# A change to a kernel

A Trainium2 kernel in raw Bass for eight cores. Each change is traced through the code before it is run; then its result is given, and at the end why.

## The inputs

From the reference program:

~~~python
D_MODEL = 1024
BATCH = 8
SEQ = 2048
DEPTH = 1
DEC_BATCH = 128
DEC_SEQ = 1
GLA_HEADS = 4
GLA_DK = 128
GLA_DV = 256
GLA_RANK = 16
GLA_TAU = 16.0
HGRN_HEADS = 8
HGRN_EXPAND = 128
HGRN_DV = 128
CHUNK = 64
DEEPNORM_ALPHA = (2.0 * DEPTH) ** 0.25
DEEPNORM_BETA = (8.0 * DEPTH) ** -0.25
NORM_EPS = 1e-5
GLA_K = GLA_HEADS * GLA_DK
GLA_V = GLA_HEADS * GLA_DV
HGRN_K = HGRN_HEADS * HGRN_EXPAND
HGRN_V = HGRN_HEADS * HGRN_DV
SPLITS = (GLA_K, GLA_K, GLA_V, GLA_V, GLA_RANK, HGRN_K, HGRN_K, HGRN_V, HGRN_V, D_MODEL, D_MODEL)
IN_DIM = int(sum(SPLITS))
SPLIT_POINTS = [int(s) for s in np.cumsum(SPLITS)[:-1]]
def setup_inputs(seed: int = 0) -> dict:
    key = jax.random.key(seed)
    ks = jax.random.split(key, 16)
    f32 = jnp.float32
    nrm = lambda k, shape, s: (jax.random.normal(k, shape, f32) * s)
    return {
        "x_prompt": nrm(ks[0], (BATCH, SEQ, D_MODEL), 1.0),
        "x_sample": nrm(ks[1], (DEC_BATCH, DEC_SEQ, D_MODEL), 1.0),
        "state_gla": nrm(ks[2], (DEPTH, DEC_BATCH, GLA_HEADS, GLA_DK, GLA_DV), 1.0),
        "state_hgrn": nrm(ks[3], (DEPTH, DEC_BATCH, HGRN_HEADS, HGRN_EXPAND, HGRN_DV), 0.5),
        "w_in": nrm(ks[4], (DEPTH, D_MODEL, IN_DIM), D_MODEL ** -0.5),
        "w_gate_lr": nrm(ks[5], (DEPTH, GLA_RANK, GLA_K), GLA_RANK ** -0.5),
        "b_gate_lr": nrm(ks[6], (DEPTH, GLA_K), 0.1),
        "gla_norm_g": 1.0 + nrm(ks[7], (DEPTH, GLA_HEADS, GLA_DV), 0.02),
        "w_br_gla": nrm(ks[8], (DEPTH, GLA_V, D_MODEL), DEEPNORM_BETA * GLA_V ** -0.5),
        "hgrn_lb_param": nrm(ks[9], (DEPTH + 1, HGRN_K), 0.1),
        "hgrn_norm_g": 1.0 + nrm(ks[10], (DEPTH, HGRN_HEADS, HGRN_DV), 0.02),
        "w_br_hgrn": nrm(ks[11], (DEPTH, HGRN_V, D_MODEL), DEEPNORM_BETA * HGRN_V ** -0.5),
        "w_out": nrm(ks[12], (DEPTH, D_MODEL, D_MODEL), DEEPNORM_BETA * D_MODEL ** -0.5),
        "ln_g": 1.0 + nrm(ks[13], (DEPTH, D_MODEL), 0.02),
        "ln_b": nrm(ks[14], (DEPTH, D_MODEL), 0.02),
    }
~~~

## The kernel

This version passes the check below. Parts that the changes do not touch are left out, as marked.

~~~python
import numpy as np
import concourse.bass as bass
import concourse.mybir as mybir
from concourse.bass_utils import run_bass_kernel_spmd
F32 = mybir.dt.float32
BF16 = mybir.dt.bfloat16
AF = mybir.ActivationFunctionType
ALU = mybir.AluOpType
NCORES = 8
D = 1024
T = 2048
NS = 16
TT = T + NS
NBLK = 4
BLK = 512
# ... lines 16 to 24 left out
QSC = 128.0 ** -0.5
# ... lines 26 to 31 left out
    def up(self, *tag, by=1):
        self.n += by
        self.events[tag] = self.n
        return by
    def at(self, *tag):
        return 1 if self.known is None else self.known[tag]
# ... lines 38 to 40 left out
        self.gla = self.u < 4
        self.nh = 1 if self.gla else 2
# ... lines 43 to 51 left out
    def i(self, h):
        return self.s % 2 if self.gla else h
# ... lines 54 to 60 left out
    def alloc(self, name, shape, dtype):
        size = 2 if dtype == BF16 else 4
        for s in shape[1:]:
            size *= s
        size = (size + 63) // 64 * 64
        assert self.cur + size <= self.top, (name, self.cur, size, self.top)
        t = self.nc.alloc_sbuf_tensor_at(name, list(shape), dtype, offset=self.cur)
        self.cur += size
        return t
def build_program(known):
# ... lines 71 to 91 left out
    R = nc.alloc_psum_tensor("R", [128, 2048], F32)
    O = nc.alloc_psum_tensor("O", [128, 1024], F32)
    X = nc.alloc_psum_tensor("X", [128, 1024], F32)
    sb = SBAlloc(nc)
# ... lines 96 to 99 left out
    ident_b = sb.alloc("identb", [128, 128], BF16)
    U4 = sb.alloc("U4", [128, 4, 128], BF16)
# ... lines 102 to 113 left out
    one_t = sb.alloc("one_t", [128, 1], F32)
    eps2 = sb.alloc("eps2", [128, 1], F32)
    warm = sb.alloc("warm", [128, 64], F32)
# ... lines 117 to 129 left out
    sq = [sb.alloc(f"sq{i}", [128, 512], F32) for i in range(2)]
    g = [sb.alloc(f"g{i}", [128, 512], F32) for i in range(2)]
    region3 = sb.cur
    sb.cur = region
    wga = sb.alloc("wga", [128, 8, 16], BF16)
    wlr = sb.alloc("wlr", [16, 512], BF16)
    gaT = sb.alloc("gaT", [16, TT], BF16)
    assert sb.cur <= region2 + 4096
# ... lines 138 to 144 stand in the diff
    G = [sb.alloc(f"G{i}", [128, 2, 512], F32) for i in range(2)]
    P = sb.alloc("P", [128, 4, 256], F32)
    Sbf = [sb.alloc(f"Sbf{i}", [128, 4, 256], BF16) for i in range(2)]
# ... lines 148 to 156 left out
    sb.cur = region
# ... lines 158 to 171 left out
    sb.cur = (nc.sbuf_base + 63) // 64 * 64 + 8 * TT * 2 + 16 * TT * 2
    xt = [sb.alloc(f"xt{i}", [128, D], F32) for i in range(8)]
    sigs = {}
    def sig(name):
        sigs[name] = Sig(nc, name, known)
        return sigs[name]
    steps = [Step(s) for s in range(32)]
# ... lines 179 to 184 left out
    ld_c = sig("ld_c")
    ld_lbp, ld_wga, ld_wlr, ld_gc = sig("ld_lbp"), sig("ld_wga"), sig("ld_wlr"), sig("ld_gc")
    ld_x = [sig(f"ld_x{b}") for b in range(5)]
    ld_x0 = [sig(f"ld_x0_{j}") for j in range(4)]
    ld_w = [[sig(f"ld_w{i}_{j}") for j in range(4)] for i in range(2)]
    ld_S0 = [sig(f"ld_S0{i}") for i in range(2)]
# ... lines 191 to 196 stand in the diff
    st_y = [sig(f"st_y{i}") for i in range(8)]
    const_pool, const_dve, lb_act = sig("const_pool"), sig("const_dve"), sig("lb_act")
    fill_done, mm1_done, u_done = sig("fill_done"), sig("mm1_done"), sig("u_done")
    o_done, ssq_done, smp_done = sig("o_done"), sig("ssq_done"), sig("smp_done")
    f1_done, f2_done = sig("f1_done"), sig("f2_done")
# ... lines 202 to 208 stand in the diff
    mrg_dve, z_dve, ln_dve = sig("mrg_dve"), sig("z_dve"), sig("ln_dve")
    ebl_pool, qe_pool, conv_pool = sig("ebl_pool"), sig("qe_pool"), sig("conv_pool")
    t1_pool, s0b_pool, fin_pool = sig("t1_pool"), sig("s0b_pool"), sig("fin_pool")
    mt_pool, y_pool = sig("mt_pool"), sig("y_pool")
    ring = []
    bank_of = {}
    def group_step(k):
        return 4 * (k // 4) + 2 + k % 4
    def sp_program(e):
        e.dma_start(out=fin[:, 128:256], in_=wga_d).then_inc(ld_wga.s, ld_wga.up(by=16))
        e.dma_start(out=P[0:16, 0:2, :].rearrange("p c t -> p (c t)"), in_=wlr_d).then_inc(ld_wlr.s, ld_wlr.up(by=16))
        e.dma_start(out=negb[:], in_=bgl_d).then_inc(ld_c.s, ld_c.up(by=16))
# ... lines 221 to 235 stand in the diff
                u = k // 4
                e.wait_ge(fin_pool.s, fin_pool.at(u, 0 if u < 4 else 1))
                e.dma_start(out=pf_d[u], in_=fin[:]).then_inc(st_fin.s, st_fin.up(u, by=16))
            if k + 2 < 32:
                e.wait_ge(st_S0[sl].s, st_S0[sl].at(k))
                e.wait_ge(s0b_pool.s, s0b_pool.at(k))
                sp_load(e, k + 2)
# ... lines 243 to 248 left out
        e.dma_start(out=lng[:], in_=lng_d).then_inc(ld_lng.s, ld_lng.up(by=16))
        e.dma_start(out=lnb[:], in_=lnb_d).then_inc(ld_lnb.s, ld_lnb.up(by=16))
# ... lines 251 to 256 left out
        for ti in range(ntile):
# ... lines 258 to 261 left out
            e.wait_ge(y_pool.s, y_pool.at(ti))
            e.dma_start(out=y_d[r0:r0 + m, :], in_=xt[ti % 8][0:m, :]).then_inc(
# ... lines 264 to 269 stand in the diff
    def sp_rows(e, k):
        u, r = k // 4, 4 * (k % 4)
        p = u % 2
        nk = 128 if u < 4 else 256
        if k > 0:
            e.wait_ge(smp_done.s, smp_done.at("out", k - 1, 1))
        e.wait_ge(s_dve.s, s_dve.at("kt", u))
        e.dma_start(out=krow[:, :, 0:nk], in_=s_kt[p][r:r + 4, 0:nk]).then_inc(ld_kr.s, ld_kr.up(k, by=16))
        e.dma_start(out=vrow[:], in_=s_v[p][r:r + 4, :]).then_inc(ld_vr.s, ld_vr.up(k, by=16))
# ... lines 279 to 285 left out
    def pool_program(e):
# ... lines 287 to 301 left out
        e.affine_select(out=U4[:], in_=U4[:], pattern=[[0, 4], [1, 128]], compare_op=ALU.is_ge, fill=0.0,
                        base=0, channel_multiplier=-1).then_inc(const_pool.s, const_pool.up("U4"))
        e.wait_ge(const_pool.s, const_pool.at("m1"))
        e.memset(msk[:, :, 0:1], 0.0).then_inc(const_pool.s, const_pool.up("msk"))
        for b in range(1, 4):
            e.dma_start(out=xT[:, :, b * BLK:(b + 1) * BLK],
                        in_=xb_d[b].rearrange("p (c t) -> p c t", c=8)).then_inc(ld_x[b].s, ld_x[b].up(by=16))
        pool_ebl(e, steps[0], 0)
        for s in range(NSTEP + 1):
            st = steps[s] if s < NSTEP else None
            p = steps[s - 1] if s > 0 else None
            if st is not None and st.u < 7:
# ... lines 314 to 328 stand in the diff
            if st is not None and st.gla:
                if s + 1 < 16:
# ... lines 331 to 355 stand in the diff
                mt_pool.s, mt_pool.up(k))
            if k in last_of and items[k][0] < 4:
# ... lines 358 to 372 left out
    def pool_t1(e, p):
        for j in range(2):
            e.wait_ge(rstd_act.s, rstd_act.at(p.s, "r"))
            e.tensor_tensor(G[p.w2][:, j, :], G[p.w2][:, j, :], rst[:, 0 if p.gla else j, :], op=ALU.mult).then_inc(
                t1_pool.s, t1_pool.up(p.s, j))
# ... lines 378 to 385 left out
    def pool_ebl(e, st, h):
        e.wait_ge(gate_act.s, gate_act.at(st.s, h, "E"))
        e.tensor_copy(EbL[st.s % 4][h][:], Eb[st.i(h)][:, :, 127]).then_inc(ebl_pool.s, ebl_pool.up(st.s, h))
# ... lines 389 to 402 left out
    def pool_samples(e, s):
        for k in range(32):
            if group_step(k) == s:
                pool_copy(e, k)
# ... lines 407 to 411 left out
    def pe_bank(e, key, reader, *tag):
        n = len(ring)
        if n >= 4:
            before, before_tag = ring[n - 4]
            e.wait_ge(before.s, before.at(*before_tag))
# ... lines 417 to 433 stand in the diff
        bank = pe_bank(e, ("ga", 0), ga_act, 0)
        e.wait_ge(const_dve.s, const_dve.at("wga"))
        for c in range(8):
            if c % 2 == 0:
                e.wait_ge(ld_x0[c // 2].s, ld_x0[c // 2].at())
            mm = e.matmul(bank[0:16, :], lhsT=wga[:, c, :], rhs=xT[:, c, 0:BLK], start=(c == 0), stop=(c == 7))
            if c % 2 == 1 and c < 7:
                pe_zeros(e, 8)
        mm.then_inc(fill_done.s, fill_done.up("ga", 0))
        e.wait_ge(const_dve.s, const_dve.at("wlr"))
# ... lines 444 to 450 stand in the diff
            if st.gla:
                pe_gla(e, st, p)
# ... lines 453 to 460 left out
    def pe_gla(e, st, p):
# ... lines 462 to 488 left out
        if p is not None:
            pe_output(e, p, 0)
        pe_v(e, st, 1)
        pe_late(e, s)
        if p is not None:
            pe_ssq(e, p)
    def pe_hgrn(e, st, p):
        s = st.s
# ... lines 497 to 518 stand in the diff
        n = BLK if b < 4 else NS
        bank = pe_bank(e, ("ga", b), ga_act, b)
        for c in range(8):
            mm = e.matmul(bank[0:16, 0:n], lhsT=wga[:, c, :], rhs=xT[:, c, b * BLK:b * BLK + n], start=(c == 0),
                          stop=(c == 7))
        mm.then_inc(fill_done.s, fill_done.up("ga", b))
    def pe_a(e, st):
        bank = pe_bank(e, ("a", st.s), gate_act, st.s, 0, "x")
        e.wait_ge(ga_act.s, ga_act.at(st.b))
        e.matmul(bank, lhsT=wlr[:, st.u * 128:(st.u + 1) * 128], rhs=gaT[:, st.t0:st.t0 + BLK], start=True,
                 stop=True).then_inc(fill_done.s, fill_done.up("a", st.s))
# ... lines 530 to 532 left out
    def pe_fm(e, st, name, h):
        if name == "f":
            base, width, reader, tag = st.wf, 256, gate_act, (st.s, h, "tanh")
        elif name == "r":
            base, width, reader, tag = st.wr, 256, silu_act, (st.s, "r", h)
        elif name == "k":
            base, width, reader, tag = st.wk, 128, ke_dve, (st.s, 0)
        elif st.gla:
            base, width, reader, tag = st.wq, 128, qe_dve, (st.s, 0)
        else:
            base, width, reader, tag = st.wq, 256, silu_act, (st.s, "q", h)
        if h == 0 and name != "k":
            pe_wait_weights(e, st, base)
        bank = pe_bank(e, (name, st.s, h), reader, *tag)
        for c in range(8):
            col = base + c * width + h * 128
            mm = e.matmul(bank, lhsT=wu[st.slot][:, col:col + 128], rhs=xT[:, c, st.t0:st.t0 + BLK], start=(c == 0),
                          stop=(c == 7))
        mm.then_inc(fill_done.s, fill_done.up(name, st.s, h))
    def pe_v(e, st, i):
        if i == 0:
            pe_wait_weights(e, st, st.wv)
        bank = pe_bank(e, ("v", st.s, i), v_dve, st.s, i)
        for j in range(2):
            for c in range(8):
                t0 = st.t0 + (2 * i + j) * 128
                mm = e.matmul(bank[:, j * 256:(j + 1) * 256], lhsT=xT[:, c, t0:t0 + 128],
                              rhs=wu[st.slot][:, st.wv + c * 256:st.wv + (c + 1) * 256], start=(c == 0), stop=(c == 7))
        mm.then_inc(fill_done.s, fill_done.up("v", st.s, i))
    def pe_mm1(e, p, h):
        i = p.i(h)
        e.wait_ge(ke_dve.s, ke_dve.at(p.s, h))
        if p.gla:
# ... lines 566 to 579 stand in the diff
                e.wait_ge(rstd_act.s, rstd_act.at(p.s - 1, "ln"))
        for c in range(4):
            x0 = c * 256 if p.gla else h * 512 + c * 128
            e.matmul(X[:, x0:x0 + p.dv], lhsT=kd[i][:, c, :], rhs=vbf[p.w2][:, c, vs], start=True, stop=True).then_inc(
                u_done.s, u_done.up(p.s, h, c))
    def pe_output(e, p, h):
        i = p.i(h)
        e.wait_ge(mask_dve.s, mask_dve.at(p.s, h))
        for j in (range(2) if p.gla else (h,)):
            e.wait_ge(conv_pool.s, conv_pool.at(p.s, j))
            if p.s > 0:
                e.wait_ge(on_dve.s, on_dve.at(p.s - 1, j))
            for c in range(4):
                out = O[:, j * 512 + c * 128:j * 512 + (c + 1) * 128]
                first = p.b == 0 and c == 0
                mm = e.matmul(out, lhsT=vbf[p.w2][:, c, j * 128:(j + 1) * 128], rhs=ATb[i][:, c, :], start=True,
                              stop=first)
# ... lines 597 to 603 stand in the diff
        if p.gla:
            e.matmul(X[:, 0:512], lhsT=ones_g[:], rhs=sqr[:, 0, :], start=True, stop=False)
            mm = e.matmul(X[:, 0:512], lhsT=ones_g[:], rhs=sqr[:, 1, :], start=False, stop=True)
        else:
            e.matmul(X[:, 0:512], lhsT=ones_h[:], rhs=sqr[:, 0, :], start=True, stop=True)
            e.wait_ge(sq_act.s, sq_act.at(p.s, 1))
            mm = e.matmul(X[:, 512:1024], lhsT=ones_h[:], rhs=sqr[:, 1, :], start=True, stop=True)
        mm.then_inc(ssq_done.s, ssq_done.up(p.s))
    def pe_early(e, s):
        for k in range(32):
            if group_step(k) == s - 1:
                pe_readout(e, k)
    def pe_mid(e, s):
        st = steps[s]
        for k in range(32):
            if group_step(k) == s:
                pe_outer(e, k)
        if st.b == 0:
            pe_sample(e, st.u)
# ... lines 623 to 629 stand in the diff
        bank = pe_bank(e, ("smp", u), s_dve, "v", u)
        w = wu[st.slot]
        if st.gla:
# ... lines 633 to 648 left out
        for c in range(8):
            mm = e.matmul(bank[0:NS, 256:512], lhsT=xT[:, c, T:TT], rhs=w[:, st.wv + c * 256:st.wv + (c + 1) * 256],
                          start=(c == 0), stop=(c == 7))
        mm.then_inc(smp_done.s, smp_done.up("p", u))
    def pe_keys(e, u):
        p = u % 2
        e.wait_ge(s_dve.s, s_dve.at("kb", u))
        bank = pe_bank(e, ("kt", u), s_dve, "kt", u)
# ... lines 657 to 677 left out
    def pe_readout(e, k):
        u = k // 4
        p = u % 2
        e.wait_ge(s0b_pool.s, s0b_pool.at(k))
        bank = pe_bank(e, ("ro", k), so_dve, k)
        for n in range(4):
            for j in range(2):
                q = 4 * (k % 4) + n
                mm = e.matmul(bank[:, j * 4 + n:j * 4 + n + 1], lhsT=S0b[:, n, j * 128:(j + 1) * 128],
                              rhs=s_qb[p][:, 0 if u < 4 else j, q:q + 1], start=True, stop=True)
        mm.then_inc(smp_done.s, smp_done.up("ro", k))
    def pe_sample_ssq(e, u):
        e.wait_ge(s_act.s, s_act.at("sq", u))
        bank = pe_bank(e, ("ssq", u), s_act, "ln", u)
        if u < 4:
            e.matmul(bank[:, 0:NS], lhsT=ones_g[:], rhs=s_sq[:, 0, :], start=True, stop=False)
            mm = e.matmul(bank[:, 0:NS], lhsT=ones_g[:], rhs=s_sq[:, 1, :], start=False, stop=True)
        else:
            mm = e.matmul(bank[:, 0:2 * NS], lhsT=ones_h[:], rhs=s_sq[:].rearrange("p j t -> p (j t)"), start=True,
                          stop=True)
        mm.then_inc(smp_done.s, smp_done.up("ssq", u))
    def pe_merge(e):
        p = steps[31]
        for k, (dc, b) in enumerate(items):
            t0, n = tb[b], tb[b + 1] - tb[b]
            if b == 0:
                e.wait_ge(ld_fw[dc % 4].s, ld_fw[dc % 4].at(dc))
            for i in range(4):
# ... lines 706 to 714 stand in the diff
                elif k == 2 and i == 0:
                    pe_ssq(e, p)
                    pe_readout(e, 30)
# ... lines 718 to 724 stand in the diff
                if i < 2:
                    bank = pe_bank(e, ("mg", k, i), th_act, k, i)
                else:
                    bank = pe_bank(e, ("mg", k, i), mrg_dve, k, i - 2)
                    if k == 6 and i == 2:
                        e.wait_ge(on_dve.s, on_dve.at(31, 1))
                    elif k == 8 and i == 2:
                        e.wait_ge(son_dve.s, son_dve.at(7, 1))
                for c in range(8):
# ... lines 734 to 737 left out
                    mm = e.matmul(bank[:, 0:n], lhsT=w[:, w0 + c * 128:w0 + (c + 1) * 128], rhs=rhs, start=(c == 0),
                                  stop=(c == 7))
                mm.then_inc(f1_done.s, f1_done.up(k, i))
    def pe_final(e):
        e.wait_ge(ld_wo.s, ld_wo.at())
        for ti in range(ntile):
            r0 = ti * 128
            m = min(128, TT - r0)
            bank = (O, X)[ti % 2]
# ... lines 747 to 749 left out
            for hh in range(2):
                for c in range(8):
                    mm = e.matmul(bank[0:m, hh * 512:(hh + 1) * 512], lhsT=mT[:, c, r0:r0 + m],
                                  rhs=wo[:, c, hh * 512:(hh + 1) * 512], start=(c == 0), stop=(c == 7))
            mm.then_inc(f2_done.s, f2_done.up(ti))
    def act_program(e):
# ... lines 756 to 762 left out
        for s in range(NSTEP):
            st = steps[s]
            p = steps[s - 1] if s > 0 else None
            if st.gla:
# ... lines 767 to 773 left out
                e.activation(out=warm[:, 2 * s:2 * s + 1], in_=one_t[:], func=AF.Exp).then_inc(warm_act.s, warm_act.up(s, "exp"))
# ... lines 775 to 778 left out
                elif p is not None:
                    act_squares(e, p)
                if p is not None:
                    act_rstd(e, p)
                act_sample_second(e, s)
            else:
                for h in range(2):
                    e.wait_ge(fill_done.s, fill_done.at("f", s, h))
                    if s > 16:
# ... lines 788 to 811 stand in the diff
                    e.activation(out=Eb[h][:].rearrange("p c t -> p (c t)"), in_=g[h][:], func=AF.Exp).then_inc(
# ... lines 813 to 821 stand in the diff
            x = xt[ti % 8]
            r = rs2[ti % 4]
            e.wait_ge(ln_dve.s, ln_dve.at(ti, "mean"))
            if ti > 0:
                e.wait_ge(norm_act.s, norm_act.at(ti - 1, "sq"))
            e.activation(out=sqj[0:m, :], in_=x[0:m, :], func=AF.Square, bias=nm[ti % 4][0:m, :],
                         accum_out=vs2[ti % 4][0:m, :]).then_inc(norm_act.s, norm_act.up(ti, "sq"))
            e.wait_ge(norm_act.s, norm_act.at(ti, "sq"))
# ... lines 830 to 848 left out
    def act_silu_r(e, st, j):
        e.wait_ge(fill_done.s, fill_done.at("r", st.s, j))
        if st.s >= 2:
            e.wait_ge(on_dve.s, on_dve.at(st.s - 2, j))
        e.activation(out=G[st.w2][:, j, :], in_=bank_of["r", st.s, j], func=AF.Silu).then_inc(
            silu_act.s, silu_act.up(st.s, "r", j))
# ... lines 855 to 874 left out
    def act_squares(e, p):
        e.wait_ge(o_done.s, o_done.at(p.s, 1))
        e.activation(out=sqr[:].rearrange("p j t -> p (j t)"), in_=O[:], func=AF.Square).then_inc(
            sq_act.s, sq_act.up(p.s, 0))
    def act_square(e, p, h):
        e.wait_ge(o_done.s, o_done.at(p.s, h))
        e.activation(out=sqr[:, h, :], in_=O[:, h * 512:(h + 1) * 512], func=AF.Square).then_inc(
            sq_act.s, sq_act.up(p.s, h))
    def act_rstd(e, p):
        n = 512 if p.gla else 1024
        r = rst[:].rearrange("p j t -> p (j t)")[:, 0:n]
        e.wait_ge(ssq_done.s, ssq_done.at(p.s))
        if p.s > 0:
            e.wait_ge(t1_pool.s, t1_pool.at(p.s - 1, 1))
        e.activation(out=r, in_=X[:, 0:n], func=AF.Ln, scale=1.0, bias=eps_t[:]).then_inc(
            rstd_act.s, rstd_act.up(p.s, "ln"))
        e.wait_ge(rstd_act.s, rstd_act.at(p.s, "ln"))
        e.activation(out=r, in_=r, func=AF.Exp, scale=-0.5).then_inc(rstd_act.s, rstd_act.up(p.s, "r"))
    def act_sample_first(e, s):
        if s % 4 == 1:
            u = s // 4
            raw = sraw[u % 2]
            e.wait_ge(s_dve.s, s_dve.at("raw", u))
            if u < 4:
                e.activation(out=raw[:, 0:32], in_=raw[:, 0:32], func=AF.Silu).then_inc(s_act.s, s_act.up("silu", u))
            else:
                e.activation(out=raw[:, 0:32], in_=raw[:, 0:32], func=AF.Tanh, scale=-0.5).then_inc(
                    s_act.s, s_act.up("tanh", u))
                e.activation(out=raw[:, 32:96], in_=raw[:, 32:96], func=AF.Silu).then_inc(
                    s_act.s, s_act.up("silu", u))
        if s % 4 == 2 and s >= 6:
            act_sample_square(e, (s - 6) // 4)
# ... lines 907 to 909 left out
    def act_sample_second(e, s):
        if s % 4 == 1:
            u = s // 4
            raw, ee = sraw[u % 2], s_e[u % 2]
            if u < 4:
# ... lines 915 to 917 left out
                e.activation(out=ee[:, 0, :], in_=ee[:, 0, :], func=AF.Ln, scale=1.0, bias=one_t[:]).then_inc(
# ... lines 919 to 922 left out
            else:
                e.wait_ge(s_act.s, s_act.at("tanh", u))
                for h in range(2):
                    hd = 2 * (u - 4) + h
                    e.activation(out=ee[:, h, :], in_=raw[:, h * NS:(h + 1) * NS], func=AF.Ln,
                                 scale=nc1[:, hd:hd + 1], bias=c2[:, hd:hd + 1]).then_inc(
# ... lines 929 to 935 stand in the diff
        e.wait_ge(smp_done.s, smp_done.at("ssq", u))
        if u > 0:
            e.wait_ge(s_dve.s, s_dve.at("t", u - 1))
        e.activation(out=s_rs[:, 0:n, :].rearrange("p j t -> p (j t)"), in_=bank_of["ssq", u][:, 0:n * NS],
                     func=AF.Ln, scale=1.0, bias=eps_t[:]).then_inc(s_act.s, s_act.up("ln", u))
        e.wait_ge(s_act.s, s_act.at("ln", u))
        e.activation(out=s_rs[:, 0:n, :], in_=s_rs[:, 0:n, :], func=AF.Exp, scale=-0.5).then_inc(
            s_act.s, s_act.up("r", u))
    def act_merge(e):
# ... lines 945 to 950 stand in the diff
                e.wait_ge(f1_done.s, f1_done.at(k, i))
                if i == 0 and k >= 2:
                    e.wait_ge(mrg_dve.s, mrg_dve.at(k - 2, 0))
                elif i == 1 and k >= 2:
                    e.wait_ge(mt_pool.s, mt_pool.at(k - 2))
                e.activation(out=(tha, thb)[i][k % 2][:, 0:n], in_=bank_of["mg", k, i][:, 0:n], func=AF.Tanh,
                             scale=0.5).then_inc(th_act.s, th_act.up(k, i))
# ... lines 958 to 967 stand in the diff
        e.memset(one_t[:], 1.0).then_inc(const_dve.s, const_dve.up("one"))
        e.memset(eps2[:], EPS / (ALPHA * ALPHA)).then_inc(const_dve.s, const_dve.up("eps2"))
        e.memset(ATb[0][:], 0.0).then_inc(const_dve.s, const_dve.up("zero"))
        e.wait_ge(ld_wga.s, ld_wga.at())
        e.tensor_copy(wga[:].rearrange("p c t -> p (c t)"), fin[:, 128:256]).then_inc(const_dve.s, const_dve.up("wga"))
        e.wait_ge(ld_wlr.s, ld_wlr.at())
        e.tensor_copy(wlr[:], P[0:16, 0:2, :].rearrange("p c t -> p (c t)")).then_inc(
            const_dve.s, const_dve.up("wlr"))
        e.wait_ge(ld_c.s, ld_c.at())
        e.tensor_scalar(negb[:], negb[:], -1.0, None, op0=ALU.mult).then_inc(const_dve.s, const_dve.up("negb"))
# ... lines 978 to 981 left out
        e.tensor_tensor(c2[:], lbp[:, 0:8], lbp[:, 8:16], op=ALU.subtract).then_inc(
            const_dve.s, const_dve.up("lbdiff"))
        e.wait_ge(lb_act.s, lb_act.at("th"))
        e.tensor_scalar(c1[:], c0[:], -0.25, 0.25, op0=ALU.mult, op1=ALU.add).then_inc(
            const_dve.s, const_dve.up("c1"))
        e.tensor_scalar(nc1[:], c0[:], 0.25, -0.25, op0=ALU.mult, op1=ALU.add).then_inc(
            const_dve.s, const_dve.up("nc1"))
        e.tensor_scalar(c2[:], c0[:], 0.25, 0.75, op0=ALU.mult, op1=ALU.add).then_inc(
# ... lines 990 to 999 stand in the diff
        for s in range(NSTEP):
            st = steps[s]
            p = steps[s - 1] if s > 0 else None
            pp = steps[s - 2] if s > 1 else None
            if s == 1:
                dve_masked(e, p, 0)
                dve_state(e, p, 0)
                dve_scan(e, st, 0)
# ... lines 1008 to 1011 left out
            if st.gla:
# ... lines 1013 to 1019 left out
                dve_mid(e, s)
                if 0 < s and s + 1 < 16:
                    dve_scan(e, steps[s + 1], 0)
                dve_small(e, s)
                dve_v(e, st, 0)
# ... lines 1025 to 1070 stand in the diff
        for c in range(4):
            x0 = c * 256 if p.gla else h * 512 + c * 128
            add = X[:, x0:x0 + p.dv]
            e.wait_ge(u_done.s, u_done.at(p.s, h, c // 2 * 2 + 1 if p.gla else 3))
            if c == 0 and p.b == 0:
                e.tensor_copy(P[:, 0, vs], add).then_inc(st_dve.s, st_dve.up(p.s, h, 0))
                continue
            if c > 0:
                e.wait_ge(st_dve.s, st_dve.at(p.s, h, c - 1))
                decay = EbL[p.s % 4][h][:, c - 1:c]
            else:
                e.wait_ge(st_dve.s, st_dve.at(p.s - 1, h, 3))
# ... lines 1083 to 1085 left out
    def dve_scan(e, st, h):
        i = st.i(h)
        e.wait_ge(gate_act.s, gate_act.at(st.s, h, "ln"))
        e.tensor_tensor_scan(g[i][:], msk[:].rearrange("p c t -> p (c t)"), g[i][:], 0.0, op0=ALU.mult,
                             op1=ALU.add).then_inc(scan_dve.s, scan_dve.up(st.s, h))
    def dve_v(e, st, i):
        e.wait_ge(fill_done.s, fill_done.at("v", st.s, i))
        e.tensor_copy(vbf[st.w2][:, 2 * i:2 * i + 2, :].rearrange("p c t -> p (c t)"),
                      bank_of["v", st.s, i]).then_inc(v_dve.s, v_dve.up(st.s, i))
    def dve_on(e, p, j):
        vc = p.vc0 + j
        e.wait_ge(t1_pool.s, t1_pool.at(p.s, j))
        e.scalar_tensor_tensor(onT[:, vc, p.t0:p.t0 + BLK], O[:, j * 512:(j + 1) * 512], gcol[:, vc:vc + 1],
                               G[p.w2][:, j, :], op0=ALU.mult, op1=ALU.mult).then_inc(on_dve.s, on_dve.up(p.s, j))
# ... lines 1100 to 1103 left out
    def dve_mid(e, s):
        for k in range(32):
            if group_step(k) == s:
                dve_update(e, k)
        if s % 4 == 0:
            u = s // 4
            raw = sraw[u % 2]
            n = 80 if u < 4 else 96
            e.wait_ge(smp_done.s, smp_done.at("p", u))
# ... lines 1113 to 1118 stand in the diff
        raw, kb, qb = sraw[u % 2], s_kb[u % 2], s_qb[u % 2]
        if u < 4:
            e.wait_ge(s_dve.s, s_dve.at("raw", u))
            e.tensor_scalar(qb[:, 0, :], raw[:, 48:64], QSC, None, op0=ALU.mult).then_inc(
                s_dve.s, s_dve.up("qb", u))
            e.tensor_copy(kb[:, 0, :], raw[:, 64:80]).then_inc(s_dve.s, s_dve.up("kb", u))
        else:
            e.wait_ge(s_act.s, s_act.at("silu", u))
            e.tensor_copy(qb[:].rearrange("p j t -> p (j t)"), raw[:, 32:64]).then_inc(s_dve.s, s_dve.up("qb", u))
            for h in range(2):
                hd = 2 * (u - 4) + h
                e.tensor_scalar(kb[:, h, :], raw[:, h * NS:(h + 1) * NS], c1[:, hd:hd + 1], c1[:, hd:hd + 1],
                                op0=ALU.mult, op1=ALU.add).then_inc(
                    s_dve.s, s_dve.up("kb", u) if h == 1 else s_dve.up("kb0", u))
    def dve_late(e, s):
        if s % 4 != 1:
            return
        u = s // 4
        nk = 128 if u < 4 else 256
        e.wait_ge(smp_done.s, smp_done.at("kt", u))
        e.tensor_copy(s_kt[u % 2][:, 0:nk], bank_of["kt", u][0:NS, 0:nk]).then_inc(s_dve.s, s_dve.up("kt", u))
    def dve_update(e, k):
        u = k // 4
        S = S0[k % 2]
# ... lines 1143 to 1157 left out
    def dve_readout(e, k):
        u = k // 4
        r = 4 * (k % 4)
        e.wait_ge(smp_done.s, smp_done.at("ro", k))
        e.tensor_copy(so[u % 2][:, :, r:r + 4],
                      bank_of["ro", k][:, 0:8].rearrange("p (j n) -> p j n", n=4)).then_inc(so_dve.s, so_dve.up(k))
    def dve_sample_on(e, u):
# ... lines 1165 to 1170 left out
        for j in range(2):
            sl = slice(r0 + j * NS, r0 + (j + 1) * NS)
            e.tensor_tensor(s_t[:, j, :], raw[:, sl], s_rs[:, 0 if u < 4 else j, :], op=ALU.mult).then_inc(
                s_dve.s, s_dve.up("t", u) if j == 1 else s_dve.up("t0", u))
        e.wait_ge(s_dve.s, s_dve.at("t", u))
        for j in range(2):
            e.scalar_tensor_tensor(onT[:, vc0 + j, T:TT], o[:, j, :], gcol[:, vc0 + j:vc0 + j + 1], s_t[:, j, :],
                                   op0=ALU.mult, op1=ALU.mult).then_inc(son_dve.s, son_dve.up(u, j))
    def dve_merge(e):
# ... lines 1180 to 1200 stand in the diff
            if k >= 2:
                e.wait_ge(mt_pool.s, mt_pool.at(k - 2))
            e.scalar_tensor_tensor(m1[k % 2][:, 0:n], tha[k % 2][:, 0:n], 1.0, bank_of["mg", k, 2][:, 0:n], op0=ALU.add,
                                   op1=ALU.mult).then_inc(mrg_dve.s, mrg_dve.up(k, 0))
            e.wait_ge(f1_done.s, f1_done.at(k, 3))
            e.wait_ge(th_act.s, th_act.at(k, 1))
            e.scalar_tensor_tensor(thb[k % 2][:, 0:n], thb[k % 2][:, 0:n], 1.0, bank_of["mg", k, 3][:, 0:n], op0=ALU.add,
                                   op1=ALU.mult).then_inc(mrg_dve.s, mrg_dve.up(k, 1))
# ... lines 1209 to 1314 left out
~~~

## The check

Each version is built for the chip and then run in the instruction-level simulator with its race detector on. The run must end, and the outputs must be finite and agree with the reference within bounds. A version can fail by a data race, a semaphore race, a deadlock, NaN or inf, wrong values, a read of memory that it has not written, or a refusal by the build. The simulator fills memory that was never written with NaN and refuses most reads of bytes that still belong to an earlier tile.

## Change 1, to the kernel above

~~~diff
--- before.py
+++ after.py
@@ -138,7 +138,7 @@
     sb.cur = region3
     Eb = [sb.alloc(f"Eb{i}", [128, 4, 128], F32) for i in range(2)]
     keT = [sb.alloc(f"keT{i}", [128, 4, 128], BF16) for i in range(2)]
-    QI = [sb.alloc(f"QI{i}", [128, 4, 256], BF16) for i in range(2)]
+    QI = [sb.alloc(f"QI{i}", [128, 4, 128], BF16) for i in range(2)]
     ATb = [sb.alloc(f"ATb{i}", [128, 4, 128], BF16) for i in range(2)]
     kd = [sb.alloc(f"kd{i}", [128, 4, 128], BF16) for i in range(2)]
     vbf = [sb.alloc(f"vbf{i}", [128, 4, 256], BF16) for i in range(2)]
@@ -191,6 +191,7 @@
     st_S0 = [sig(f"st_S0{i}") for i in range(2)]
     ld_kr, ld_vr = sig("ld_kr"), sig("ld_vr")
     st_fin = sig("st_fin")
+    kd_dma = [sig(f"kd_dma{i}") for i in range(2)]
     ld_fw = [sig(f"ld_fw{i}") for i in range(4)]
     ld_wo, ld_lng, ld_lnb = sig("ld_wo"), sig("ld_lng"), sig("ld_lnb")
     ld_xt = [sig(f"ld_xt{i}") for i in range(8)]
@@ -202,7 +203,7 @@
     ga_act, silu_act, gate_act = sig("ga_act"), sig("silu_act"), sig("gate_act")
     sq_act, rstd_act, s_act = sig("sq_act"), sig("rstd_act"), sig("s_act")
     th_act, norm_act, warm_act = sig("th_act"), sig("norm_act"), sig("warm_act")
-    mask_dve, kd_dve, st_dve = sig("mask_dve"), sig("kd_dve"), sig("st_dve")
+    mask_dve, st_dve = sig("mask_dve"), sig("st_dve")
     v_dve, scan_dve, ke_dve = sig("v_dve"), sig("scan_dve"), sig("ke_dve")
     qe_dve, on_dve, s_dve = sig("qe_dve"), sig("on_dve"), sig("s_dve")
     s0_dve, so_dve, son_dve = sig("s0_dve"), sig("so_dve"), sig("son_dve")
@@ -221,15 +222,26 @@
         e.dma_start(out=fin[:, 0:128], in_=xs_d).then_inc(ld_x[4].s, ld_x[4].up(by=16))
         e.dma_start(out=lbp[:], in_=lbp_d).then_inc(ld_lbp.s, ld_lbp.up(by=16))
         e.dma_start(out=gcol[:], in_=ng_d).then_inc(ld_gc.s, ld_gc.up(by=16))
-        e.wait_ge(fill_done.s, fill_done.at("k", 1, 0))
-        for k in range(2):
-            sp_load(e, k)
-        sp_rows(e, 0)
-        for k in range(32):
+        for s in range(34):
+            if s < 16:
+                sp_keys(e, steps[s], 0)
+            elif s < 32 and s % 4 != 1:
+                for h in range(2):
+                    sp_keys(e, steps[s], h)
+            if s == 1:
+                for k in range(2):
+                    sp_load(e, k)
+                sp_rows(e, 0)
+            k = s - 2
+            if k < 0:
+                continue
             sl = k % 2
             e.wait_ge(s0_dve.s, s0_dve.at(k, 3))
             e.dma_start(out=s1_d[k // 4, :, 4 * (k % 4):4 * (k % 4) + 4, :], in_=S0[sl][:]).then_inc(
                 st_S0[sl].s, st_S0[sl].up(k, by=16))
+            if 16 <= s < 32 and s % 4 == 1:
+                for h in range(2):
+                    sp_keys(e, steps[s], h)
             if k + 1 < 32:
                 sp_rows(e, k + 1)
             if k % 4 == 2:
@@ -264,6 +276,17 @@
                 st_y[ti % 8].s, st_y[ti % 8].up(ti, by=16))
         for i in range(8):
             e.wait_ge(st_y[i].s, st_y[i].at(ntile - 1 - (ntile - 1 - i) % 8))
+    def sp_keys(e, st, h):
+        s, i = st.s, st.i(h)
+        e.wait_ge(ke_dve.s, ke_dve.at(s, h))
+        if s > 16:
+            e.wait_ge(u_done.s, u_done.at(s - 1, h, 3))
+        elif s == 16:
+            e.wait_ge(u_done.s, u_done.at(14 + h, 0, 3))
+        elif s >= 2:
+            e.wait_ge(u_done.s, u_done.at(s - 2, 0, 3))
+        e.dma_start_transpose(out=kd[i][:], in_=keT[i][:].rearrange("p c t -> p (c t)")).then_inc(
+            kd_dma[i].s, kd_dma[i].up(s, h, by=16))
     def sp_load(e, k):
         e.dma_start(out=S0[k % 2][:], in_=s0_d[k // 4, :, 4 * (k % 4):4 * (k % 4) + 4, :]).then_inc(
             ld_S0[k % 2].s, ld_S0[k % 2].up(k, by=16))
@@ -314,15 +337,22 @@
                 for j in ((0, 1), (2,), (3,), ())[st.b]:
                     if j < (3 if st.u + 1 < 4 else 4):
                         if st.u > 0:
-                            e.wait_ge(fill_done.s, fill_done.at("v", 4 * st.u - 1, 1))
+                            e.wait_ge(fill_done.s, fill_done.at("v" if st.u <= 4 else "r", 4 * st.u - 1, 1))
                         pool_weights(e, st.u + 1, j)
             elif st is not None and st.b < 2:
-                e.wait_ge(fill_done.s, fill_done.at("v", 27, 1))
+                e.wait_ge(fill_done.s, fill_done.at("r", 27, 1))
                 pool_fw(e, st.b)
             elif st is None:
-                e.wait_ge(fill_done.s, fill_done.at("v", 31, 1))
+                e.wait_ge(fill_done.s, fill_done.at("r", 31, 1))
                 pool_fw(e, 2)
                 pool_fw(e, 3)
+            if st is not None and not st.gla:
+                if s > 16:
+                    pool_t1(e, steps[s - 2])
+                for h in range(2):
+                    pool_ebl(e, st, h)
+            elif st is None:
+                pool_t1(e, steps[30])
             if p is not None:
                 for h in range(p.nh):
                     pool_conv(e, p, h)
@@ -331,25 +361,27 @@
                     pool_ebl(e, steps[s + 1], 0)
                 pool_samples(e, s)
             elif st is not None:
-                pool_samples(e, s)
                 for h in range(2):
-                    pool_ebl(e, st, h)
-                    e.wait_ge(gate_act.s, gate_act.at(s, h, "E"))
+                    e.wait_ge(silu_act.s, silu_act.at(s, "q", h))
                     if p is not None and s > 16:
                         e.wait_ge(o_done.s, o_done.at(s - 1, h))
                     elif s == 16:
                         e.wait_ge(o_done.s, o_done.at(s - 1, 1))
-                    e.tensor_tensor(QI[h][:, :, 0:128], sq[h][:].rearrange("p (c t) -> p c t", t=128), Eb[h][:],
+                    e.tensor_tensor(QI[h][:], sq[h][:].rearrange("p (c t) -> p c t", t=128), Eb[h][:],
                                     op=ALU.mult).then_inc(qe_pool.s, qe_pool.up(s, h))
+                pool_samples(e, s)
             else:
                 pool_copy(e, 30)
-            if p is not None and st is not None:
+            if p is not None and st is not None and st.gla:
                 pool_t1(e, p)
         for k, (dc, b) in enumerate(items):
             t0, n = tb[b], tb[b + 1] - tb[b]
             if k == 2:
                 pool_copy(e, 31)
+                e.wait_ge(o_done.s, o_done.at(31, 1))
+            elif k == 5:
                 pool_t1(e, steps[31])
+            elif k == 10:
                 e.wait_ge(on_dve.s, on_dve.at(31, 1))
             e.wait_ge(mrg_dve.s, mrg_dve.at(k, 1))
             e.tensor_tensor(mT[:, dc, t0:t0 + n], m1[k % 2][:, 0:n], thb[k % 2][:, 0:n], op=ALU.add).then_inc(
@@ -417,17 +449,6 @@
         ring.append((reader, tag))
         bank_of[key] = R[:, n % 4 * 512:(n % 4 + 1) * 512]
         return bank_of[key]
-    def pe_pair(e, key, reader, *tag):
-        if len(ring) % 2:
-            ring.append(ring[-4])
-        n = len(ring)
-        for i in range(2):
-            if n >= 4:
-                before, before_tag = ring[n - 4 + i]
-                e.wait_ge(before.s, before.at(*before_tag))
-        ring.extend([(reader, tag)] * 2)
-        bank_of[key] = R[:, n % 4 * 512:(n % 4 + 2) * 512].rearrange("p (c t) -> p c t", t=256)
-        return bank_of[key]
     def pe_program(e):
         e.wait_ge(const_dve.s, const_dve.at("zero"))
         pe_zeros(e, 14)
@@ -444,7 +465,7 @@
         pe_a(e, steps[0])
         pe_zeros(e, 8)
         e.wait_ge(const_pool.s, const_pool.at("oh"))
-        e.wait_ge(const_dve.s, const_dve.at("qi", 1))
+        e.wait_ge(const_dve.s, const_dve.at("identb"))
         for s in range(NSTEP):
             st = steps[s]
             p = steps[s - 1] if s > 0 else None
@@ -497,22 +518,22 @@
         pe_fm(e, st, "f", 0)
         pe_fm(e, st, "f", 1)
         pe_mm1(e, p, 0)
-        pe_fm(e, st, "q", 0)
+        pe_v(e, st, 0)
         if p.nh == 2:
             pe_mm1(e, p, 1)
+        if s % 4 == 3:
+            pe_sample_ssq(e, (s - 7) // 4)
+        pe_v(e, st, 1)
         pe_early(e, s)
-        pe_update(e, p, 0)
+        pe_fm(e, st, "q", 0)
+        for h in range(p.nh):
+            pe_update(e, p, h)
         pe_fm(e, st, "q", 1)
-        if p.nh == 2:
-            pe_update(e, p, 1)
         pe_fm(e, st, "r", 0)
-        pe_output(e, p, 0)
+        for h in range(p.nh):
+            pe_output(e, p, h)
+        pe_mid(e, s)
         pe_fm(e, st, "r", 1)
-        pe_mid(e, s)
-        if p.nh == 2:
-            pe_output(e, p, 1)
-        pe_v(e, st, 0)
-        pe_v(e, st, 1)
         pe_late(e, s)
         pe_ssq(e, p)
     def pe_ga(e, b):
@@ -566,14 +587,15 @@
             e.wait_ge(qe_dve.s, qe_dve.at(p.s, 0))
         else:
             e.wait_ge(qe_pool.s, qe_pool.at(p.s, h))
-        bank = pe_pair(e, ("m", p.s, h), kd_dve, p.s, h)
+        bank = pe_bank(e, ("m", p.s, h), mask_dve, p.s, h)
         for c in range(4):
-            mm = e.matmul(bank[:, c, :], lhsT=keT[i][:, c, :], rhs=QI[i][:, c, :], start=True, stop=True)
+            mm = e.matmul(bank[:, c * 128:(c + 1) * 128], lhsT=keT[i][:, c, :], rhs=QI[i][:, c, :], start=True,
+                          stop=True)
         mm.then_inc(mm1_done.s, mm1_done.up(p.s, h))
     def pe_update(e, p, h):
         i = p.i(h)
         vs = p.vs(h)
-        e.wait_ge(kd_dve.s, kd_dve.at(p.s, h))
+        e.wait_ge(kd_dma[i].s, kd_dma[i].at(p.s, h))
         if h == 0:
             e.wait_ge(v_dve.s, v_dve.at(p.s, 1))
             if p.s > 0:
@@ -597,7 +619,7 @@
                 if not first:
                     prev = Sbf[1 - p.w2][:, 3, j * 128:(j + 1) * 128] if c == 0 else Sbf[p.w2][:, c - 1,
                                                                                                j * 128:(j + 1) * 128]
-                    mm = e.matmul(out, lhsT=prev, rhs=QI[i][:, c, 0:128], start=False, stop=True)
+                    mm = e.matmul(out, lhsT=prev, rhs=QI[i][:, c, :], start=False, stop=True)
             mm.then_inc(o_done.s, o_done.up(p.s, j))
     def pe_ssq(e, p):
         e.wait_ge(sq_act.s, sq_act.at(p.s, 0))
@@ -623,7 +645,7 @@
     def pe_late(e, s):
         if s % 4 == 1:
             pe_keys(e, s // 4)
-        if s % 4 == 2 and s >= 6:
+        if s < 16 and s % 4 == 2 and s >= 6:
             pe_sample_ssq(e, (s - 6) // 4)
     def pe_sample(e, u):
         st = steps[4 * u]
@@ -706,9 +728,9 @@
                 if k == 0 and i < 2:
                     pe_mm1(e, p, i)
                 elif k == 0 and i == 2:
-                    pe_readout(e, 29)
                     pe_update(e, p, 0)
                     pe_update(e, p, 1)
+                    pe_readout(e, 29)
                     pe_outer(e, 30)
                 elif k == 1 and i in (1, 2):
                     pe_output(e, p, i - 1)
@@ -718,7 +740,7 @@
                     pe_outer(e, 31)
                 elif k == 3 and i == 0:
                     pe_readout(e, 31)
-                elif k == 4 and i == 0:
+                elif k == 4 and i == 2:
                     pe_sample_ssq(e, 7)
                 w0 = (dc % 2) * 4096 + i * 1024
                 w = wu[(dc % 4) // 2]
@@ -788,24 +810,17 @@
                         e.wait_ge(ke_dve.s, ke_dve.at(s - 1, h))
                     e.activation(out=th[h][:], in_=bank_of["f", s, h], func=AF.Tanh, scale=-0.5).then_inc(
                         gate_act.s, gate_act.up(s, h, "tanh"))
-                for h in range(2):
-                    e.wait_ge(fill_done.s, fill_done.at("q", s, h))
-                    e.activation(out=sq[h][:], in_=bank_of["q", s, h], func=AF.Silu).then_inc(
-                        silu_act.s, silu_act.up(s, "q", h))
-                act_silu_r(e, st, 0)
-                if not p.gla:
-                    act_square(e, p, 0)
-                act_silu_r(e, st, 1)
-                act_sample_first(e, s)
+                if s % 4 == 1:
+                    act_sample_first(e, s)
                 for h in range(2):
                     hd = st.hd + h
                     e.wait_ge(gate_act.s, gate_act.at(s, h, "tanh"))
                     e.activation(out=g[h][:], in_=th[h][:], func=AF.Ln, scale=nc1[:, hd:hd + 1],
                                  bias=c2[:, hd:hd + 1]).then_inc(gate_act.s, gate_act.up(s, h, "ln"))
-                if p.gla:
-                    act_squares(e, p)
-                else:
-                    act_square(e, p, 1)
+                if s > 16:
+                    act_rstd(e, steps[s - 2])
+                if s % 4 == 3:
+                    act_sample_rstd(e, (s - 7) // 4)
                 for h in range(2):
                     hd = st.hd + h
                     e.wait_ge(scan_dve.s, scan_dve.at(s, h))
@@ -813,9 +828,25 @@
                         gate_act.s, gate_act.up(s, h, "E"))
                     e.activation(out=g[h][:], in_=g[h][:], func=AF.Exp, scale=-1.0, bias=lc1[:, hd:hd + 1]).then_inc(
                         gate_act.s, gate_act.up(s, h, "I"))
-                act_rstd(e, p)
                 act_sample_second(e, s)
-            e.activation(out=warm[:, 2 * s + 1:2 * s + 2], in_=one_t[:], func=AF.Silu).then_inc(warm_act.s, warm_act.up(s, "silu"))
+                e.activation(out=warm[:, 2 * s:2 * s + 1], in_=one_t[:], func=AF.Silu).then_inc(
+                    warm_act.s, warm_act.up(s, "silu"))
+                for h in range(2):
+                    e.wait_ge(fill_done.s, fill_done.at("q", s, h))
+                    e.activation(out=sq[h][:], in_=bank_of["q", s, h], func=AF.Silu).then_inc(
+                        silu_act.s, silu_act.up(s, "q", h))
+                act_silu_r(e, st, 0)
+                if p.gla:
+                    act_squares(e, p)
+                else:
+                    act_square(e, p, 0)
+                    act_square(e, p, 1)
+                if s % 4 == 2:
+                    act_sample_first(e, s)
+                act_silu_r(e, st, 1)
+            if st.gla:
+                e.activation(out=warm[:, 2 * s + 1:2 * s + 2], in_=one_t[:], func=AF.Silu).then_inc(
+                    warm_act.s, warm_act.up(s, "silu"))
         act_merge(e)
         for ti in range(ntile):
             m = min(128, TT - ti * 128)
@@ -929,7 +960,7 @@
                         s_act.s, s_act.up("e2", u, h))
                 e.wait_ge(s_act.s, s_act.at("e2", u, 1))
                 e.activation(out=ee[:], in_=ee[:], func=AF.Exp).then_inc(s_act.s, s_act.up("e", u))
-        if s % 4 == 2 and s >= 6:
+        if s < 16 and s % 4 == 2 and s >= 6:
             act_sample_rstd(e, (s - 6) // 4)
     def act_sample_rstd(e, u):
         n = 1 if u < 4 else 2
@@ -945,6 +976,7 @@
         p = steps[31]
         e.wait_ge(ke_dve.s, ke_dve.at(31, 1))
         e.wait_ge(qe_pool.s, qe_pool.at(31, 1))
+        act_rstd(e, steps[30])
         for k, (dc, b) in enumerate(items):
             n = tb[b + 1] - tb[b]
             for i in range(2):
@@ -958,10 +990,10 @@
             if k == 1:
                 act_square(e, p, 0)
                 act_square(e, p, 1)
-            elif k == 2:
-                act_rstd(e, p)
             elif k == 3:
                 act_sample_square(e, 7)
+            elif k == 4:
+                act_rstd(e, p)
                 act_sample_rstd(e, 7)
     def dve_program(e):
         e.memset(eps_t[:], EPS).then_inc(const_dve.s, const_dve.up("eps"))
@@ -990,10 +1022,6 @@
             const_dve.s, const_dve.up("lb"))
         e.wait_ge(const_pool.s, const_pool.at("ident"))
         e.tensor_copy(ident_b[:], ident_f[:]).then_inc(const_dve.s, const_dve.up("identb"))
-        e.wait_ge(const_dve.s, const_dve.at("identb"))
-        for i in range(2):
-            e.tensor_copy(QI[i][:, :, 128:256], ident_b[:].unsqueeze(1).broadcast_to([128, 4, 128])).then_inc(
-                const_dve.s, const_dve.up("qi", i))
         e.wait_ge(const_pool.s, const_pool.at("msk"))
         e.wait_ge(ld_gc.s, ld_gc.at())
         dve_scan(e, steps[0], 0)
@@ -1025,46 +1053,49 @@
                 dve_v(e, st, 1)
                 dve_late(e, s)
             else:
+                dve_v(e, st, 0)
                 if p.nh == 2:
                     dve_masked(e, p, 1)
+                dve_scan(e, st, 0)
+                dve_v(e, st, 1)
+                dve_scan(e, st, 1)
                 dve_early(e, s)
                 for h in range(2):
                     if h < p.nh:
                         dve_state(e, p, h)
                     dve_on(e, pp, h)
-                dve_mid(e, s)
-                dve_small(e, s)
-                dve_scan(e, st, 0)
-                dve_v(e, st, 0)
-                dve_scan(e, st, 1)
-                dve_v(e, st, 1)
-                dve_late(e, s)
                 for h in range(2):
                     e.wait_ge(gate_act.s, gate_act.at(s, h, "I"))
+                    if s > 16:
+                        e.wait_ge(kd_dma[h].s, kd_dma[h].at(s - 1, h))
+                    else:
+                        e.wait_ge(kd_dma[h].s, kd_dma[h].at(14 + h, 0))
                     e.scalar_tensor_tensor(keT[h][:].rearrange("p c t -> p (c t)"), th[h][:], 1.0, g[h][:], op0=ALU.add,
                                            op1=ALU.mult).then_inc(ke_dve.s, ke_dve.up(s, h))
-            if s % 4 == 2 and s >= 6:
-                dve_sample_on(e, (s - 6) // 4)
+                dve_small(e, s)
+                dve_mid(e, s)
+                dve_late(e, s)
         dve_merge(e)
         dve_final(e)
     def dve_gla_query(e, st):
         s, i = st.s, st.i(0)
         e.wait_ge(fill_done.s, fill_done.at("q", s, 0))
         e.wait_ge(gate_act.s, gate_act.at(s, 0, "E"))
-        e.scalar_tensor_tensor(QI[i][:, :, 0:128], bank_of["q", s, 0].rearrange("p (c t) -> p c t", t=128), QSC,
+        e.scalar_tensor_tensor(QI[i][:], bank_of["q", s, 0].rearrange("p (c t) -> p c t", t=128), QSC,
                                Eb[i][:], op0=ALU.mult, op1=ALU.mult).then_inc(qe_dve.s, qe_dve.up(s, 0))
     def dve_gla_key(e, st):
         s, i = st.s, st.i(0)
         e.wait_ge(fill_done.s, fill_done.at("k", s, 0))
         e.wait_ge(gate_act.s, gate_act.at(s, 0, "I"))
+        if s >= 2:
+            e.wait_ge(kd_dma[i].s, kd_dma[i].at(s - 2, 0))
         e.tensor_tensor(keT[i][:].rearrange("p c t -> p (c t)"), bank_of["k", s, 0], g[i][:], op=ALU.mult).then_inc(
             ke_dve.s, ke_dve.up(s, 0))
     def dve_masked(e, p, h):
         i = p.i(h)
         e.wait_ge(mm1_done.s, mm1_done.at(p.s, h))
-        m = bank_of["m", p.s, h]
-        e.tensor_tensor(ATb[i][:], m[:, :, 0:128], U4[:], op=ALU.mult).then_inc(mask_dve.s, mask_dve.up(p.s, h))
-        e.tensor_copy(kd[i][:], m[:, :, 128:256]).then_inc(kd_dve.s, kd_dve.up(p.s, h))
+        m = bank_of["m", p.s, h].rearrange("p (c t) -> p c t", t=128)
+        e.tensor_tensor(ATb[i][:], m, U4[:], op=ALU.mult).then_inc(mask_dve.s, mask_dve.up(p.s, h))
     def dve_state(e, p, h):
         vs = p.vs(h)
         e.wait_ge(ebl_pool.s, ebl_pool.at(p.s, h))
@@ -1113,6 +1144,8 @@
             e.tensor_copy(raw[:, 0:n], bank_of["smp", u][:, 0:n]).then_inc(s_dve.s, s_dve.up("raw", u))
             e.tensor_copy(s_v[u % 2][:], bank_of["smp", u][0:NS, 256:512]).then_inc(s_dve.s, s_dve.up("v", u))
     def dve_small(e, s):
+        if s % 4 == 3 and s >= 7:
+            dve_sample_on(e, (s - 7) // 4)
         if s % 4 != 1:
             return
         u = s // 4
@@ -1180,21 +1213,21 @@
         p = steps[31]
         dve_masked(e, p, 0)
         dve_masked(e, p, 1)
-        dve_readout(e, 29)
         for h in range(2):
             dve_state(e, p, h)
             dve_on(e, steps[30], h)
+        dve_readout(e, 29)
         dve_update(e, 30)
         for k, (dc, b) in enumerate(items):
             n = tb[b + 1] - tb[b]
             if k == 2:
                 dve_readout(e, 30)
                 dve_update(e, 31)
+            elif k == 3:
+                dve_readout(e, 31)
+            elif k == 6:
                 for j in range(2):
                     dve_on(e, p, j)
-            elif k == 3:
-                dve_readout(e, 31)
-            elif k == 5:
                 dve_sample_on(e, 7)
             e.wait_ge(f1_done.s, f1_done.at(k, 2))
             e.wait_ge(th_act.s, th_act.at(k, 0))
~~~

### Trace

1. Hunks in diff order.
- QI goes from 256 to 128 columns; everything allocated after it moves down 2048 bytes.
- `kd_dma[2]` is added and `kd_dve` removed.
- The SP loop covers 34 steps and calls `sp_keys`, a DMA transpose keT -> kd.
- Pool: weight waits move from "v" to "r"; ebl comes earlier for s>=16, with t1(s-2) ahead of it for s>16, and samples come after QI. The merge waits are split over k=2, 5 and 10.
- PE: `pe_pair` is removed and m uses one R bank. The `pe_hgrn` order, the sample-ssq placement and the merge order change.
- ACT: for s>=16, Ln and Exp come before the q/r Silu, and rstd lags by one more step.
- DVE: identity copies are removed, the step order changes, and keT writes wait on `kd_dma`. Sample-on moves to s%4==3 and the merge is reordered.

2. New operands. `dma_start_transpose` is issued from SP and moves BF16 with 128 partitions into SBUF. The Trainium skill allows transposes from SP or ACT, 2-byte, to SBUF, with partitions a multiple of 16; all hold. keT free is (c,t), so [128,512] gives out[t,c,k] in kd [128,4,128], which is the lhsT that `pe_update` needs. The skill warns that two transposing streams corrupt each other; every printed transpose is on SP, so there is one stream. The Pool DMAs printed are plain.

3. Semaphore race on `kd_dma`? In GLA, i=s%2. s=2 issues on `kd_dma[0]` only after `u_done(0,0,3)`, and `pe_update(0)` waited for `kd_dma[0].at(0,0)`=16. s=16 h=0 waits u_done(14,0,3) and h=1 waits u_done(15,0,3). s=17 h waits u_done(16,h,3). s=31 waits u_done(30,h,3). There is never more than one DMA outstanding per semaphore, and the same waits free kd from its matmul readers.

4. keT overwritten while the DMA reads it? GLA: `if s >= 2: e.wait_ge(kd_dma[i].s, kd_dma[i].at(s - 2, 0))`. s=16 uses `at(14 + h, 0)`, matching keT[0] and keT[1]; s=17 on uses `at(s - 1, h)`. The mm1 readers finished before `dve_masked`, earlier on DVE. Closed.

5. SP order and deadlock. s=1: keys(1), loads 0 and 1, rows(0), which waits "kt" 0 from `dve_late(1)`. The old wait on fill "k",1,0 is implied by ke_dve(1,0), since `dve_gla_key` waits for it. s=16: keys need ke(16) and u_done(15); the store then needs s0_dve(14), because `group_step(14)`=16 and DVE runs it in `dve_mid` after ke. s=17: s0_dve(15), then keys(17), then rows(16) on "kt" 4 from `dve_late(17)`. kd_dma(17) is first needed in step 18. s=20: the fin wait needs state(19), hence kd_dma(19), issued at iteration 19. s=32: no keys; rows(31) precedes the fin wait. No cycle.

6. R ring in step s (no sample): f0, f1, m0, v0, m1, v1, ro, q0, q1, r0, outer, r1. v1 needs f1 read by tanh; q0 needs v0; q1 needs m1; r0 needs v1. DVE reads m0 (its call lies in lines left out), v0, m1, scan0, v1, scan1, ro, in agreement. At s%4==3, ssq sits between m1 and v1, and q1 needs its Ln. ACT reaches that after `act_rstd(s-2)` and before q Silu, so q1 does not depend on itself. In GLA, m takes one slot instead of two, which lengthens the distance to reuse. `start=True` on four slices of one bank clears bits, but each slice is a complete product.

7. Is Eb[h] overwritten by Exp before Pool reads it? The Exp waits only for scan(s,h). For s>=17, scan follows masked(p,1); mm1(p,1) waited for qe_pool(p,1); Pool puts ebl(p) before QI(p). For s=16, scans now precede `dve_state(15)`, so its ebl_pool wait no longer helps. However, ACT step 15 ran act_rstd(14), waiting for t1_pool(13), which Pool issues after ebl(15) in step 14. Each Pool core works in order and t1's completion covers all cores. Closed.

8. g at s=16: Ln no longer follows the q fill, which had implied ke(15,0). tanh skips the ke wait (`if s > 16`). Does anything order keT(15)'s read of g[1] before Ln(16,1)? The "k" bank's reader is ke_dve(15,0). If k precedes v0, then v0, v1, f0, f1 follow it, so f1's ring wait, or an earlier one, is that reader, and tanh(16,1) follows f1. Both Ln calls come after both tanh calls. The position of k in `pe_gla` is in lines left out; the tail printed has v1 last, and nothing printed opposes this order.

9. sq and QI. Silu q(s) waits fill "q",s,h; PE issues q0 after mm1(p,1), which waited for qe_pool(p,1), so sq's old reader is finished. QI waits silu and o_done(s-1,h). The removed E wait is repeated inside `pool_ebl`, issued earlier on Pool.

10. X, O, rst and sqr. pe_update(p) waits rstd(p-1,"ln"), now in ACT step s before E. s=17: act_rstd(15) waits ssq_done(15), the end of PE step 16, and t1(14), Pool step 15. Squares of p follow act_rstd(s-2), freeing sqr. pe_ssq's X write follows o_done, conv_pool and thus state(p); head 1 has its own bank and waits sq(p,1). pe_output waits on_dve(p-1), which DVE runs in step s after t1(s-2). Pool runs that t1 before conv(p). No cycle.

11. Weights. The last `pe_hgrn` reader of wu is r1, after `pe_mid` and the sample projection; later `pe_late` uses no projection. `"v" if st.u <= 4` covers steps up to 15, where `pe_gla` ends with v1; then "r" serves 19, 23, 27 and 31.

12. Samples. Square(u=3) is at s=18, ssq and Ln at 19, sample-on at 19. u=2: rstd at 14, sample-on at 15. Ln(3) waits "t",2 from step 15. sraw[0] is rewritten at step 8, after sample-on(0) at 7. u=6 falls at 31 and u=7 in the merge.

13. Merge. act_rstd(30) precedes the th loop, so pe_update(31) at k=0 can run; Pool t1(30) precedes conv(31), so on(30) and readout 29 run. Squares(31) after k=1, pe_ssq at k=2, readout 31 at k=3, sample square after k=3, sample ssq at k=4 i=2, both rstds after k=4, t1(31) at Pool k=5, on(31) and sample-on at DVE k=6. PE waits on_dve(31,1) at k=6 i=2 and son at k=8; each needs only mrg up to k=5. mg(5,1) needs the ssq Ln after ACT k=4, which does not need it.

14. mT aliasing moved by 2048 bytes, and the on_dve wait moved to k=10. The addresses and `items` are left out. The o_done(31,1) wait at k=2 covers ATb, vbf, Sbf and QI readers; kd and keT DMAs are covered through DVE state(31), before any mrg_dve. G's last reader is covered only from k=10, so dc 0 and 1 must stay below G. If mT starts at Eb (an assumption), two rows of 4128 bytes end at 8256, while G starts at 16384 after Eb 4096, keT, QI, ATb, kd 2048 each and vbf 4096. That would close it.

15. Forecast: no fault follows from the printed lines. The riskiest access is keT's overwrite beside the transpose reading it, closed by `kd_dma[h].at(s - 1, h)` and `at(14 + h, 0)`. Residual doubt rests on g at s=16, on mT and on the transpose's 3-D output form. A pass is expected.

Verdict before the run: it passes the check (chance of passing: 77 in 100).

### Result

The version passed the check.

## Why change 1 passed

A near version failed with a data race:

~~~text
RaceCondition: Single-core race (core 0)
WRITE(wu1_46) without proper synchronization with prior op READ(wu1_46) which is PE instruction #4126, but this WRITE is only synchronized with PE instructions through #4125. The current op is SDMA packets on SWDGE queue 0 (qPoolDynamic) engines 0,1,2,3,4,5,6,7,8,9,10,11,12,13,14,15 (#38 on engine 0).
Prior Instruction I-5267 :  PE Matmult out=[dt.float32@R_set+1024:[[2048, 128], [1, 512]]] in=[dt.bfloat16@xT_43_set+1536:[[16512, 128], [1, 512]], dt.bfloat16@wu1_46_set+4224:[[8192, 128], [1, 128]]] start_tensor_calc=True stop_tensor_calc=False tile_size=(128, 128) tile_position=(0, 0) 
[cut]
~~~

From that version to this one:

~~~diff
--- before.py
+++ after.py
@@ -338,11 +338,11 @@
                     if j < (3 if st.u + 1 < 4 else 4):
                         if st.u > 0:
-                            e.wait_ge(fill_done.s, fill_done.at("v", 4 * st.u - 1, 1))
+                            e.wait_ge(fill_done.s, fill_done.at("v" if st.u <= 4 else "r", 4 * st.u - 1, 1))
                         pool_weights(e, st.u + 1, j)
             elif st is not None and st.b < 2:
-                e.wait_ge(fill_done.s, fill_done.at("v", 27, 1))
+                e.wait_ge(fill_done.s, fill_done.at("r", 27, 1))
                 pool_fw(e, st.b)
             elif st is None:
-                e.wait_ge(fill_done.s, fill_done.at("v", 31, 1))
+                e.wait_ge(fill_done.s, fill_done.at("r", 31, 1))
                 pool_fw(e, 2)
                 pool_fw(e, 3)
@@ -741,5 +741,5 @@
                 elif k == 3 and i == 0:
                     pe_readout(e, 31)
-                elif k == 4 and i == 0:
+                elif k == 4 and i == 2:
                     pe_sample_ssq(e, 7)
                 w0 = (dc % 2) * 4096 + i * 1024
@@ -991,7 +991,8 @@
                 act_square(e, p, 0)
                 act_square(e, p, 1)
+            elif k == 3:
+                act_sample_square(e, 7)
             elif k == 4:
                 act_rstd(e, p)
-                act_sample_square(e, 7)
                 act_sample_rstd(e, 7)
     def dve_program(e):
~~~

The easiest break was refilling `wu` while PE still reads it. Change 1 moves both `pe_v` calls ahead of `q` and `r` in `pe_hgrn`, so `fill_done.at("v", ..., 1)` no longer marks the unit's last weight read. The last is now `pe_fm(e, st, "r", 1)`, after `pe_mid`.

The near version kept the "v" waits in its Pool weight loads. Its message names a Pool-queue DMA writing `wu1` against PE #4126, with order known only through #4125. That matmul takes `lhsT` from `wu1` at 4224 = 4096 + 128 and `xT` from 1536. By the code this is a `pe_fm` matmul with c = 0, h = 1 in a block b = 3. It is `r` for h = 1 by elimination: in `pe_hgrn` `f` precedes `v`, `pe_gla` ends its weight reads with `v`, and Pool waits on `silu_act.at(s, "q", h)`, which follows `q`, before any later step's refill. The layout offset `wr` is not printed. The message does not tell whether the writer is `pool_weights` or `pool_fw`.

The passing version waits `fill_done.at("v" if st.u <= 4 else "r", 4 * st.u - 1, 1)` and on "r" 27 and 31. "v" remains right for step 15, because `pe_gla` still ends its weight reads with `pe_v(e, st, 1)`.

The rule comes from the code and the message: a refill must wait for the last reader of the part of that slot that it overwrites. In the kernel before the change, `pe_v(e, st, 1)` was the last `wu` reader, which protected the same "v" waits.

On a chip. No chip run of this version is shown, and a pass in the simulator leaves that open.

The trace in hindsight. The forecast was right. Step 11 decided it: r1 is the last reader, and "r" serves steps 19, 23, 27 and 31.

Two false steps. Step 1: not everything allocated after `QI` moves down; `xt` is allocated later from a cursor computed from `nc.sbuf_base`, so it stays where it was. Step 14: "G's last reader is covered only from k=10". It is covered from k=6: `pe_merge` waits `on_dve.at(31, 1)` at `k == 6 and i == 2`, `mrg_dve(6, 1)` needs `f1_done(6, 3)`, issued after that wait, and Pool waits `mrg_dve.at(k, 1)` before each `mT` write.

Step 8 rested on left-out lines of `pe_gla`, step 6 on the unprinted `dve_masked(e, p, 0)`, and step 14 on an assumed `mT` address. The pass settles their doubts, and the transpose's output form, for the simulator only.

To carry over. When a reorder of matmuls moves a unit's last read of a weight buffer, check that every refill of the columns read there waits on the new last reader, separately for each kind of step.
